# A change to a kernel

A Trainium2 kernel in Tile. Each change is traced through the code before it is run; then its result is given, and at the end why.

## The inputs

From the reference program:

~~~python
D_MODEL = 1024
BATCH = 1
SEQ = 512
DEPTH = 1
DEC_BATCH = 8
DEC_SEQ = 1
PAST_LEN = 1024
PAGE_SIZE = 128
SSM_W = D_MODEL // 2
SSM_GROUP = 16
SSM_GROUPS = SSM_W // SSM_GROUP
SSM_STATE = 64
HEAD_DIM = 64
N_HEADS = (D_MODEL - SSM_W) // HEAD_DIM
KV_HEADS = 2
Q_PER_KV = N_HEADS // KV_HEADS
NSA_W = N_HEADS * HEAD_DIM
MIX_W = SSM_W + NSA_W
KV_W = KV_HEADS * HEAD_DIM
CMP_BLOCK = 32
CMP_STRIDE = 16
CMP_HID = 2 * HEAD_DIM
SLC_BLOCK = 64
TOP_N = 16
N_LOCAL_BLOCKS = 2
WINDOW = 512
Q_BLOCK = 128
ROPE_THETA = 500000.0
ROPE_DIM = HEAD_DIM // 4
RMS_EPS = 1e-6
NEG_INF = -1e30
IN_W = 2 * SSM_W + 2 * NSA_W + 6 * KV_W + 3 * N_HEADS
IN_SPLITS = (SSM_W, 2 * SSM_W, 2 * SSM_W + NSA_W, 2 * SSM_W + 2 * NSA_W, 2 * SSM_W + 2 * NSA_W + 6 * KV_W)
kernel_name = 'hymba_s5_nsa_decode_step'
~~~

The reference program's inputs, by name, type and shape:

~~~text
x_prompt: float32 [1, 512, 1024]
x_sample: float32 [8, 1, 1024]
cache_kv: float32 [1, 80, 128, 4, 2, 64]
cache_win: float32 [1, 8, 512, 2, 2, 64]
state_ssm_re: float32 [1, 8, 32, 64]
state_ssm_im: float32 [1, 8, 32, 64]
page_table: int32 [8, 8]
norm_w: float32 [1, 1024]
w_in: float32 [1, 1024, 2840]
gate_b: float32 [1, 8, 3]
q_norm_w: float32 [1, 64]
k_norm_w: float32 [1, 3, 64]
cmp_pe: float32 [1, 2, 32, 64]
cmp_w1: float32 [1, 2, 2048, 128]
cmp_b1: float32 [1, 2, 128]
cmp_w2: float32 [1, 2, 128, 64]
ssm_lam_re: float32 [1, 32, 64]
ssm_lam_im: float32 [1, 32, 64]
ssm_log_step: float32 [1, 32]
ssm_b_re: float32 [1, 32, 64, 16]
ssm_b_im: float32 [1, 32, 64, 16]
ssm_c_re: float32 [1, 32, 16, 64]
ssm_c_im: float32 [1, 32, 16, 64]
ssm_d: float32 [1, 512]
w_glu: float32 [1, 512, 1024]
w_out: float32 [1, 1024, 1024]
~~~

## The kernel

This version passes the check below. Parts that the changes do not touch are left out, as marked.

~~~python
import math
from contextlib import ExitStack
import concourse.bass as bass
import concourse.tile as tile
from concourse import mybir
from concourse._compat import with_exitstack
F32 = mybir.dt.float32
F32R = mybir.dt.float32r
BF16 = mybir.dt.bfloat16
I32 = mybir.dt.int32
AF = mybir.ActivationFunctionType
ALU = mybir.AluOpType
AX = mybir.AxisListType
AFTER = mybir.DependencyInfo(mybir.DependencyClass.Sync, mybir.DependencyReason.DATA)
PSUM = bass.MemoryType.PSUM
# ... lines 16 to 36 left out
):
    nc = tc.nc
    G, T = nc.gpsimd, nc.tensor
# ... lines 40 to 50 left out
    V, S = PsumFirst(nc.vector), PsumFirst(nc.scalar)
# ... lines 52 to 62 left out
    def pt_(name, cols=1024, dt=F32, parts=128):
        return big.tile([parts, cols], dt, tag="P", name=nm(name), bufs=NP)
# ... lines 65 to 68 left out
    def st(shape, name, dt=F32, bufs=1, tag=None):
        n = nm(name)
        return sm.tile(shape, dt, tag=tag or n, name=n, bufs=bufs)
# ... lines 72 to 80 left out
    def pb(use):
        tag = ROUTE[use]
        return psum.tile([128, 512], F32, tag=tag, name=nm(tag), bufs=BANKS[tag])
# ... lines 84 to 87 left out
        T.matmul(out, ah, bh, start=start, stop=False, skip_group_check=True)
        T.matmul(out, al, bh, start=False, stop=False, skip_group_check=True)
        T.matmul(out, ah, bl, start=False, stop=stop, skip_group_check=True)
# ... lines 91 to 131 left out
        for _ in range(n):
# ... lines 133 to 181 left out
        tiles = []
# ... lines 183 to 224 left out
    def row_table(i):
# ... lines 226 to 230 left out
        if i % 2:
            S.copy(rsT[:, 128 * i - 128:128 * i + 128], pr[0][:, 128 * i - 128:128 * i + 128])
        return (c_,)
    xsT = st([128, 64], "xsT", tag="xsT")
    def sample_scale():
# ... lines 236 to 239 left out
        V.tensor_tensor(xsT.rearrange("p (k n) -> p k n", n=8), p[:, 0:64].rearrange("p (k n) -> p k n", n=8),
                        nwT.unsqueeze(2).to_broadcast([128, 8, 8]), op=ALU.mult)
        return (i_,)
    def sample_split():
        for kp in range(4):
            dst = h3(hTh[kp])[:, :, 512:520]
            p3 = xsT[:, 16 * kp:16 * kp + 16].rearrange("p (k n) -> p k n", n=8)
            S.copy(dst, p3)
            i_ = V.tensor_tensor(h3(hTl[kp])[:, :, 512:520], p3, dst.bitcast(F32), op=ALU.subtract)
# ... lines 249 to 263 left out
    with ExitStack() as s_:
        for i_ in tail:
            s_.enter_context(tc.issue_after(i_.ins))
        Wu.append(prep(256))
    last["x"] = last["split"]
    def chan_mm(W, evac_b, evac_a, first=False):
        A = pb("a")
        if first:
            for k in range(8):
                for c2 in range(2):
                    csl = slice(128 * c2, 128 * c2 + 128)
# ... lines 275 to 278 left out
            for k in range(8):
                for c2 in range(2):
                    csl = slice(128 * c2, 128 * c2 + 128)
# ... lines 282 to 285 left out
        for c2 in range(2):
            csl = slice(128 * c2, 128 * c2 + 128)
# ... lines 288 to 301 left out
    def u_mm(wc, W):
        ts = [k3("uT", 528) for _ in range(2)]
# ... lines 304 to 314 left out
        for c2 in range(2):
# ... lines 316 to 322 left out
            U.append(tv)
# ... lines 324 to 332 left out
    identb = st([128, 128], "identb", BF16)
    with tc.issue_after(last["x"].ins):
        V.tensor_copy(identb, ident)
    identr = st([128, 128], "identr", F32R)
    with tc.issue_after(last["x"].ins):
        V.tensor_copy(identr, ident)
    causb = st([128, 128], "causb", BF16)
    with tc.issue_after(last["x"].ins):
        V.tensor_copy(causb, cst[:, C_CAUS:C_CAUS + 128])
    cmaskb = st([128, 4, 32], "cmaskb", BF16)
    with tc.issue_after(last["x"].ins):
        V.tensor_copy(cmaskb.rearrange("p a b -> p (a b)"), cst[:, C_CMASK:C_CMASK + 128])
    kvt = [big.tile([128, 768], F32, tag="kv", name=f"kvt{i}", bufs=5) for i in range(4)]
    kvs = big.tile([8, 768], F32, tag="kv", name="kvs", bufs=5)
# ... lines 347 to 354 left out
    def put(i, c, src, copy):
        n, kv_, qk_ = rowset(i)
        if c < 2:
            copy(qk_[:, 256 * c:256 * c + 256], src[:, 0:256])
            return
        kd = c - 2
        copy(kv_[:, 256 * kd:256 * kd + 256], src[:, 0:256])
# ... lines 362 to 366 left out
    def qkv_prep(c):
        n = QKV[c][1]
        pz = pb("ph")
        def use(raw, k0, nk):
            for k in range(k0, k0 + nk):
                q = k % 4
                T.matmul(pz[32 * q:32 * q + 8, :n], xsT[:, 8 * k:8 * k + 8], raw[:, k - k0], start=(k < 4), stop=(k >= 4),
                         skip_group_check=True, tile_position=(0, 32 * q))
        W = prep(*QKV[c], use=use)
        zs = k3("zs", n, 8)
        S.copy(zs, pz[0:8, :n])
        for q in range(1, 4):
            V.tensor_tensor(zs, pz[32 * q:32 * q + 8, :n], zs, op=ALU.add)
        put(4, c, zs, S.copy)
        return W
    def qkv_mm(c, W):
        n = QKV[c][1]
        for i in range(4):
            tsl = slice(128 * i, 128 * i + 128)
# ... lines 386 to 393 left out
    with tc.issue_after(last["x"].ins):
        V.tensor_copy(lsb.rearrange("p (a n) -> p a n", n=64), ls.unsqueeze(2).to_broadcast([16, 2, 64]))
# ... lines 396 to 416 left out
    def exp_exact(out, x, n, r):
# ... lines 418 to 420 left out
        V.tensor_scalar(n, n, MAGIC, None, op0=ALU.subtract)
# ... lines 422 to 424 left out
        V.tensor_scalar(n, n, 127.0, 8388608.0, op0=ALU.add, op1=ALU.mult)
# ... lines 426 to 429 left out
        V.scalar_tensor_tensor(out, out, 1.0, pw2.bitcast(F32), op0=ALU.add, op1=ALU.mult)
    exp_exact(dt_, spT[:, 34:50], t1, t2)
    V.tensor_tensor(nr, lr, dt_, op=ALU.mult)
    V.tensor_tensor(ang, li, dt_, op=ALU.mult)
    exp_exact(mag, nr, t1, t2)
    V.tensor_scalar(t2, ang, 1.0 / (2 * pi), MAGIC, op0=ALU.mult, op1=ALU.add)
    V.tensor_scalar(t2, t2, MAGIC, None, op0=ALU.subtract)
# ... lines 437 to 442 left out
    V.tensor_scalar(ur, t1, 1536.0, None, op0=ALU.add)
    V.tensor_scalar(ur, ur, 1536.0, None, op0=ALU.subtract)
    V.tensor_tensor(ui, t1, ur, op=ALU.subtract)
# ... lines 446 to 448 left out
    S.activation(cs, t2, AF.Sin, bias=hpi, scale=-1.0)
# ... lines 450 to 454 left out
    UW = [st([128, 16, NE], "UW", bufs=2, tag="Ssl") for _ in range(2)]
    gk = lambda t: t.rearrange("p (g k) -> p g k", k=NE)
    th_, tn = k2("th", 16 * NE), k2("tn", 16 * NE)
    kb = kk8.unsqueeze(1).to_broadcast([128, 16, NE])
    V.tensor_tensor(gk(th_), ur.unsqueeze(2).to_broadcast([128, 16, NE]), kb, op=ALU.mult)
    V.tensor_scalar(tn, th_, 1.0 / (2 * pi), MAGIC, op0=ALU.mult, op1=ALU.add)
    V.tensor_scalar(tn, tn, MAGIC, None, op0=ALU.subtract)
# ... lines 462 to 464 left out
    V.tensor_tensor(gk(tn), ui.unsqueeze(2).to_broadcast([128, 16, NE]), kb, op=ALU.mult)
    V.tensor_tensor(th_, th_, tn, op=ALU.add)
# ... lines 467 to 469 left out
    S.activation(UW[0].rearrange("p g k -> p (g k)"), tn, AF.Sin, bias=hpi, scale=-1.0)
    V.tensor_tensor(ar, mag, cs, op=ALU.mult)
    V.tensor_tensor(ai, mag, sn, op=ALU.mult)
    V.tensor_tensor(den, lr, lr, op=ALU.mult)
    V.tensor_tensor(t1, li, li, op=ALU.mult)
    V.tensor_tensor(den, den, t1, op=ALU.add)
    V.reciprocal(den, den)
    V.tensor_scalar(nr, ar, 1.0, None, op0=ALU.subtract)
    V.tensor_tensor(t1, nr, lr, op=ALU.mult)
    V.tensor_tensor(t2, ai, li, op=ALU.mult)
    V.tensor_tensor(t1, t1, t2, op=ALU.add)
    V.tensor_tensor(fr, t1, den, op=ALU.mult)
    V.tensor_tensor(t1, ai, lr, op=ALU.mult)
    V.tensor_tensor(t2, nr, li, op=ALU.mult)
    V.tensor_tensor(t1, t1, t2, op=ALU.subtract)
    V.tensor_tensor(fi, t1, den, op=ALU.mult)
    def cmul(eng, orr, oi, xr, xi, yr, yi, s1, s2):
        eng.tensor_tensor(s1, xr, yr, op=ALU.mult)
        eng.tensor_tensor(s2, xi, yi, op=ALU.mult)
        eng.tensor_tensor(orr, s1, s2, op=ALU.subtract)
# ... lines 490 to 499 left out
    bc = lambda t, e, n: t[:, e:e + 1].to_broadcast([128, n, 16])
# ... lines 501 to 503 left out
    V.tensor_tensor(mag8, mag, mag, op=ALU.mult)
    V.tensor_tensor(mag8, mag8, mag8, op=ALU.mult)
    V.tensor_tensor(mag8, mag8, mag8, op=ALU.mult)
    CTr, CTi, CNi = part_of(16, 16), part_of(16, 16), st([128, 16, 16], "CNi", tag="CNi")
    for src, ct_ in ((c_re, CTr), (c_im, CTi)):
# ... lines 509 to 514 left out
        for g2 in range(2):
            S.copy(ct_[64 * g2:64 * g2 + 64], pv[:, :, g2, :])
    V.tensor_scalar(CNi, CTi, -1.0, None, op0=ALU.mult)
    br_t, bi_t = k2("br", 256), k2("bi", 256)
# ... lines 519 to 522 left out
    cmul(V, bbr, bbi, g3(br_t), g3(bi_t), fr.unsqueeze(2).to_broadcast([128, 16, 16]),
         fi.unsqueeze(2).to_broadcast([128, 16, 16]), g3(k2("bs", 256)), g3(k2("bs", 256)))
# ... lines 525 to 542 left out
    with tc.issue_after(last["x"].ins):
        V.tensor_tensor(Dm[96:128].rearrange("p (g c) -> p g c", c=16), Dm[96:128].rearrange("p (g c) -> p g c", c=16),
                        cst[96:128, C_DM:C_DM + 16].unsqueeze(1).to_broadcast([32, 32, 16]), op=ALU.mult)
    def ssm_tables(sq):
        gs = slice(4 * sq, 4 * sq + 4)
        P_ = pt_("P")
# ... lines 549 to 551 left out
        def pw4(t, e0):
            return t[:, e0:e0 + 8, gs].rearrange("p e g -> p g e").unsqueeze(3).to_broadcast([128, 4, 8, 16])
        def c4(t):
            return t[:, gs].unsqueeze(2).to_broadcast([128, 4, 8, 16])
        V.tensor_tensor(v4(pt1), pw4(pwr, 1), c4(bbr), op=ALU.mult)
        V.tensor_tensor(v4(pt2), pw4(pni, 1), c4(bbi), op=ALU.mult)
        V.tensor_tensor(Pr, pt1, pt2, op=ALU.add)
        V.tensor_tensor(v4(pt1), pw4(pwr, 1), c4(bbi), op=ALU.mult)
        V.tensor_tensor(v4(pt2), pw4(pwi, 1), c4(bbr), op=ALU.mult)
        V.tensor_tensor(Pi, pt1, pt2, op=ALU.add)
        for g2 in range(2):
            sl = slice(64 * g2, 64 * g2 + 64)
            S.copy(cb[sl, 0, :, g2, :], CTr[sl, gs])
            S.copy(cb[sl, 1, :, g2, :], CNi[sl, gs])
        WX = pt_("WX")
        for a in range(2):
# ... lines 568 to 570 left out
            S.copy(WX[:, 512 * a:512 * a + 512], p)
        p = pb("tr")
        for a in range(2):
            for gp in range(4):
                T.matmul(p[32 * gp:32 * gp + 32, 0:128], cb[:, a, gp].rearrange("p a c -> p (a c)"),
                         P_[:, 512 * a + 128 * gp:512 * a + 128 * gp + 128], start=(a == 0), stop=(a == 1),
                         skip_group_check=True, tile_position=(0, 32 * gp))
        ktt = k1("ktt")
        S.copy(ktt, p[:, 0:128])
# ... lines 580 to 583 left out
        S.copy(k3_, p[:, :128].rearrange("p (g c) -> p g c", c=16))
# ... lines 585 to 587 left out
        WY = pt_("WY")
        w1_, w2_ = k2("wt"), k2("wt")
        V.tensor_tensor(v4(w1_), pw4(pwr, 0), c4(CTr), op=ALU.mult)
        V.tensor_tensor(v4(w2_), pw4(pni, 0), c4(CTi), op=ALU.mult)
        V.tensor_tensor(WY[:, 0:512], w1_, w2_, op=ALU.add)
        V.tensor_tensor(v4(w1_), pw4(pni, 0), c4(CTr), op=ALU.mult)
        V.tensor_tensor(v4(w2_), pw4(pwr, 0), c4(CNi), op=ALU.mult)
        V.tensor_tensor(WY[:, 512:1024], w1_, w2_, op=ALU.add)
        E = k2("E").rearrange("p (a g k) -> p a g k", a=2, k=64)
        for a in range(2):
            S.copy(E[:, a, :, 0:32], UW[a][:, gs, 0:32])
        es = k2("es").rearrange("p (b a g k) -> p b a g k", b=2, a=2, k=32)
        for b in range(2):
            V.tensor_tensor(es[:, b], E[:, :, :, 0:32], UW[b][:, gs, 32:33].unsqueeze(1).to_broadcast([128, 2, 4, 32]), op=ALU.mult)
        V.tensor_tensor(E[:, 0, :, 32:64], es[:, 0, 0], es[:, 1, 1], op=ALU.subtract)
        V.tensor_tensor(E[:, 1, :, 32:64], es[:, 0, 1], es[:, 1, 0], op=ALU.add)
        return WX, WY, E
    def ssm_run(sq, tabs):
        gs = slice(4 * sq, 4 * sq + 4)
        WX, WY, E = tabs
        S.copy(coef.rearrange("p (g k) -> p g k", k=64)[:, :, 1:64], mag8[:, gs].unsqueeze(2).to_broadcast([128, 4, 63]))
        X = k2("Xc", 576).rearrange("p (a g n) -> p a g n", a=2, n=72)
        for a in range(2):
            p = pb("ac")
            for gp in range(4):
                for g2 in range(2):
                    T.matmul(p[64 * g2:64 * g2 + 64, 72 * gp:72 * gp + 72],
                             WX[:, 512 * a + 128 * gp + 64 * g2:512 * a + 128 * gp + 64 * g2 + 64],
                             U[sq][:, 2 * gp + g2, 8:80], start=(gp == 0), stop=(gp == 3), skip_group_check=True,
                             tile_position=(0, 64 * g2))
            S.copy(X[:, a], p[:, :288].rearrange("p (g n) -> p g n", n=72))
        ga = pt_("ga")
# ... lines 620 to 622 left out
        ebc = lambda a: E[:, a:a + 1].to_broadcast([128, 2, 4, 64])
        V.tensor_tensor(A, X[:, :, :, 0:64], ebc(0), op=ALU.mult)
        V.tensor_tensor(C, X[:, :, :, 0:64], ebc(1), op=ALU.mult)
        V.tensor_tensor(A[:, 0], A[:, 0], C[:, 1], op=ALU.add)
        V.tensor_tensor(A[:, 1], A[:, 1], C[:, 0], op=ALU.subtract)
        TT = pt_("TT")
# ... lines 629 to 632 left out
        V.tensor_tensor(A, B, ebc(0), op=ALU.mult)
        V.tensor_tensor(C, B, ebc(1), op=ALU.mult)
        HB = k2("HB", 584).rearrange("p (a g n) -> p a g n", a=2, n=73)
        S.copy(HB[:, :, :, 0:9], h09[:, :, :, gs].rearrange("p a b g -> p a g b"))
        for a, op in enumerate((ALU.subtract, ALU.add)):
            V.tensor_tensor(HB[:, a, :, 9:73], A[:, a], C[:, 1 - a], op=op)
        S.copy(hfin[:, :, gs], HB[:, :, :, 72])
        S.copy(hs[:, :, :, gs], X[:, :, :, 64:72].rearrange("p a g b -> p a b g"))
        ysb = ga[:, 0:576]
        py = [pb("tr"), pb("tr")]
        for gp in range(4):
            for b in range(2):
                for g2 in range(2):
                    sl = slice(64 * g2, 64 * g2 + 64)
                    for c in range(2):
                        o = 512 * b + 128 * gp + 64 * c
                        T.matmul(py[g2][64 * c:64 * c + 64, 72 * gp:72 * gp + 72], WY[sl, o:o + 64], HB[sl, b, gp, 0:72],
                                 start=(gp == 0 and b == 0), stop=False, skip_group_check=True, tile_position=(64 * g2, 64 * c))
        for gp in range(4):
            for g2 in range(2):
                for c in range(2):
                    T.matmul(py[g2][64 * c:64 * c + 64, 72 * gp:72 * gp + 72], TT[:, 512 * c + 2 * gp + g2:512 * c + 512:8],
                             U[sq][:, 2 * gp + g2, 0:72], start=False, stop=True, skip_group_check=True,
                             tile_position=(0, 64 * c))
        for g2 in range(2):
            S.copy(ysb.rearrange("p (a b n) -> p a b n", b=2, n=72)[:, :, g2, :],
# ... lines 659 to 665 left out
    def ssm_states():
        h1 = k2("h1").rearrange("p (z a b g) -> p z a b g", z=2, a=2, g=16)
        for z, t in enumerate((ar, ai)):
            V.tensor_tensor(h1[:, z], h0, t.unsqueeze(1).unsqueeze(1).to_broadcast([128, 2, 8, 16]), op=ALU.mult)
        V.tensor_tensor(hs, hs, h1[:, 0], op=ALU.add)
        V.tensor_tensor(hs[:, 0], hs[:, 0], h1[:, 1, 1], op=ALU.subtract)
        V.tensor_tensor(hs[:, 1], hs[:, 1], h1[:, 1, 0], op=ALU.add)
        p = pb("tr")
        for part in range(2):
            T.transpose(p[:16, 128 * part:128 * part + 128], hfin[:, part, :], ident)
            T.transpose(p[:, 256 + 128 * part:384 + 128 * part], hs[:, part].rearrange("p b g -> p (b g)"), ident)
# ... lines 677 to 680 left out
        for part, dp, dsm in ((0, sre_p, sre_s), (1, sim_p, sim_s)):
            nc.sync.dma_start(dp[0, 0].rearrange("(a c) n -> a (c n)", c=2), hfo[:, 128 * part:128 * part + 128])
            nc.sync.dma_start(dsm[0].rearrange("b (a c) n -> (b a) (c n)", c=2), hso[:, 128 * part:128 * part + 128])
    def norm_rope(i, keys):
        n, kv_, q_ = rowset(i)
        if keys:
            src = kv_.rearrange("p (k v n) -> p k v n", v=2, n=128)[:, :, 0, :]
            hd, h, sh = src.rearrange("p k (g d) -> p k g d", g=2), 6, (n, 3, 2)
            nw_ = nw4[:n, 1:4].unsqueeze(2).to_broadcast([n, 3, 2, 64])
            e = lambda t: t.rearrange("p (k g) d -> p k g d", g=2)
            bc = lambda t: t.unsqueeze(1).unsqueeze(1).to_broadcast([n, 3, 2, 8])
        else:
            src = q_
            hd, h, sh = src.rearrange("p (h d) -> p h d", d=64), 8, (n, 8)
            nw_ = nw4[:n, 0:1].to_broadcast([n, 8, 64])
            e = lambda t: t
            bc = lambda t: t.unsqueeze(1).to_broadcast([n, 8, 8])
        sq = k3("sq", 64 * h, n)
        S.activation(sq.rearrange("p (k n) -> p k n", n=128) if keys else sq, src, AF.Square)
        V.tensor_tensor(hd, hd, nw_, op=ALU.mult)
        rs = st([n, 14], "rsq", bufs=2, tag=f"rsq{n}")[:, 0:h]
        V.tensor_reduce(rs, sq.rearrange("p (h d) -> p h d", d=64), axis=AX.X, op=ALU.add)
# ... lines 703 to 706 left out
        rb = e(rs.unsqueeze(2)) if keys else rs.unsqueeze(2)
        V.tensor_tensor(hd, hd, rb.to_broadcast([*sh, 64]), op=ALU.mult)
# ... lines 709 to 712 left out
        V.tensor_tensor(x1, r_[0], r_[1], op=ALU.subtract)
# ... lines 714 to 724 left out
    sg = [[ht("sg"), ht("sg")] for _ in range(2)]
    sgv = lambda j, ct: sg[j][ct // 2][:, 512 * (ct % 2):512 * (ct % 2) + 512]
    sgS = [st([128, 4, 8], "sgS") for _ in range(2)]
# ... lines 728 to 732 left out
    def gate_mm(i, W):
        j, wc = i // 2, i % 2
        def evac_b(c2, B):
            V.tensor_tensor(sgv(j, 2 * wc + c2)[:, 256:512], B[:, 0:256], rsT[:, 256:512], op=ALU.mult)
            S.copy(sgS[j][:, 2 * wc + c2], B[:, 256:264])
        def evac_a(A):
            V.tensor_tensor(sg[j][wc].rearrange("p (c n) -> p c n", c=2)[:, :, 0:256], A,
                            rsT[:, 0:256].unsqueeze(1).to_broadcast([128, 2, 256]), op=ALU.mult)
        yield from chan_mm(W, evac_b, evac_a)
    def silu2(z, th):
        S.activation(th, z, AF.Tanh, scale=0.5)
        V.scalar_tensor_tensor(z, th, 1.0, z, op0=ALU.add, op1=ALU.mult)
# ... lines 745 to 758 left out
    def dense():
# ... lines 760 to 787 left out
        Wg.append(gate_prep(1))
# ... lines 789 to 791 left out
        Wg.append(gate_prep(2))
# ... lines 793 to 796 left out
        Wg.append(gate_prep(3))
        norm_rope(2, False)
        norm_rope(3, False)
        yield 1
        run(gate_mm(2, Wg[2]))
        yield 1
        run(gate_mm(3, Wg[3]))
    u_mm(0, Wu[0])
    merge((dense(), 10), (ssm_all(), 12))
    QB = st([128, 4, 2, 32], "QB", tag="CNi")
    V.memset(QB, 0.0)
    KN = st([128, 2, 8], "KN")
    p = pb("tr")
    qsv = k3("qsv", 512, 8).rearrange("p (r g d) -> p r g d", r=4, g=2)
    V.tensor_copy(qsv, qsr.rearrange("p (g r d) -> p r g d", g=2, d=64))
    for r in range(4):
        T.transpose(p[:, 8 * r:8 * r + 8], qsv[:, r].rearrange("p g d -> p (g d)"), ident[:8, :8])
    for kd in range(2):
        T.transpose(p[:, 32 + 8 * kd:40 + 8 * kd], kvs[:, 256 * (kd + 1):256 * (kd + 1) + 128], ident[:8, :8])
    qv = p[:, 0:32].rearrange("p (r a b) -> p a b r", r=4, b=2)
    for g in range(2):
        for b2 in range(2):
            V.tensor_copy(QB[64 * g:64 * g + 64, :, b2, 4 * g:4 * g + 4], qv[64 * g:64 * g + 64, :, b2, :])
# ... lines 820 to 833 stand in the diff
            S.copy(ks[:, kd, :, 0], kz)
# ... lines 835 to 842 stand in the diff
            p = pb("qk")
            for kd in range(2):
                for a in range(2):
                    T.transpose(p[:, 256 * a + 128 * kd:256 * a + 128 * kd + 128].bitcast(F32R),
                                ks[:, kd, g, a].rearrange("p e d -> p (e d)"), identr)
            for a in range(2):
                S.copy(KTv(g, a)[:, :, 128 * i:128 * i + 128],
                              p[:, 256 * a:256 * a + 256].rearrange("p (k n) -> p k n", n=128))
            yield 1
    yTh, yTl, wg = [], [], []
    mixS = st([128, 8, 8], "mixS", tag="xsT")
    def load_y():
        for q in range(4):
            raw = k2("yT", 520)
            nc.sync.dma_start(raw, scr_y[128 * q:128 * q + 128])
            if q % 2 == 0:
                yTh.append(ht("yTh", 1040, F32R))
                yTl.append(ht("yTl", 1040, F32R))
            sl = slice(520 * (q % 2), 520 * (q % 2) + 520)
            split(yTh[q // 2][:, sl], yTl[q // 2][:, sl], raw)
    def glu_prep(ct):
        raw, hi, lo = pt_("wg"), ht("wgh", 1024, F32R), ht("wgl", 1024, F32R)
        rv = raw.rearrange("p (k a n) -> p k a n", a=2, n=128)
# ... lines 866 to 870 left out
    def glu(ct, hi, lo):
        y = lambda t, k, a, n: t[k // 2][:, 520 * (k % 2) + a:520 * (k % 2) + a + n]
        nat = sgv(0, ct).rearrange("p (k t) -> p t k", t=8)
        for n, t0 in ((264, 0), (256, 4)):
            A = [None, None]
            bank = pb("glu")
            for a in (1, 0):
                if n == 264 and a == 0:
                    bank = pb("glu")
                A[a] = bank[:, 256 * a:256 * a + 256] if n == 256 else bank[:, 0:264]
                for k in range(4):
                    wsl = slice(256 * k + 128 * a, 256 * k + 128 * a + 128)
# ... lines 883 to 893 left out
    def load_w1(tile_):
        r = [[tile_("W1r") for _ in range(2)] for _ in range(2)]
# ... lines 896 to 906 left out
    def gelu2(out, pin, n, bias):
        xb, x2 = k3("gx"), k3("gx2")
        for kd in range(2):
            S.activation(xb[:, n * kd:n * kd + n], pin(kd), AF.Identity, bias=bias[:, kd:kd + 1])
        xx, yy = xb[:, :2 * n], x2[:, :2 * n]
        S.activation(yy, xx, AF.Square)
        V.tensor_scalar(yy, yy, 0.044715, 1.0, op0=ALU.mult, op1=ALU.add)
        V.tensor_tensor(yy, yy, xx, op=ALU.mult)
        S.activation(yy, yy, AF.Tanh, scale=GC)
        V.scalar_tensor_tensor(out, yy, 1.0, xx, op0=ALU.add, op1=ALU.mult)
    kcT = st([128, 2, 2, 32], "kcT", F32R)
    vbd = st([128, 2, 4, 64], "vbd", tag="Dm")
    W1h = [[None] * 2 for _ in range(2)]
    W1l = [[None] * 2 for _ in range(2)]
    def compress_prompt():
# ... lines 922 to 930 left out
        XPv = [k2("XP", 528).rearrange("p (j n) -> p j n", n=66) for _ in range(2)]
        for kd in range(2):
            V.tensor_copy(XPv[kd][:, :, 64:66], peT[:, 16 * kd:16 * kd + 16].rearrange("p (a j) -> p j a", j=8))
        ch = pt_("ch")
# ... lines 935 to 945 left out
        for kd in range(2):
            for jp in range(8):
                for a in range(2):
                    for c in range(2):
                        o = 128 * jp + 64 * c
                        T.matmul(ph[64 * c:64 * c + 64, 65 * kd:65 * kd + 65], W1r[kd][a][:, o:o + 64], XPv[kd][:, jp, a:a + 65],
                                 start=(kd == 0 and jp == 0 and a == 0), stop=(jp == 7 and a == 1), skip_group_check=True,
                                 tile_position=(0, 64 * c))
# ... lines 954 to 957 left out
        V.memset(vbd, 0.0)
        pk = pb("cmp")
        for e in range(2):
            T.matmul(pk[64 * e:64 * e + 64, 0:64], w2[:, 0, :], hidp[:, 0:64], start=True, stop=True, tile_position=(0, 64 * e))
        kcs = k1("kcs", 64)
        S.mul(kcs, pk[:, 0:64], 0.5)
        V.tensor_copy(kcT[:, :, 0, :], kcs.rearrange("p (g c) -> p g c", g=2))
        V.tensor_tensor(kcT[:, :, 1, :], kcs.rearrange("p (g c) -> p g c", g=2), kcT[:, :, 0, :].bitcast(F32), op=ALU.subtract)
        pk = pb("cmp")
        for r in range(4):
            for g in range(2):
                T.matmul(pk[32 * r:32 * r + 32, 64 * g:64 * g + 64], hidp[:, 64 + 32 * g:64 + 32 * g + 32], w2[:, 1, :],
                         start=(g == 0), stop=(g == 1), skip_group_check=True, tile_position=(0, 32 * r))
        for r in range(4):
            sl = slice(32 * r, 32 * r + 32)
            S.mul(vbd[sl, :, r, :], pk[sl, 0:128].rearrange("p (g d) -> p g d", g=2), 0.5)
        yield 1
    sg4 = [t.rearrange("p (r n) -> p r n", n=512) for t in sg[1]]
    after_qk, after_pv = [], []
    def attention(i):
        n = 128 * (i + 1)
        qsl = slice(128 * i, 128 * i + 128)
        den_ = st([128, 3, 8], "den", bufs=2, tag="den")
        cf = st([128, 8, 3], "cf", bufs=2, tag="cf")
# ... lines 982 to 989 stand in the diff
        V.tensor_reduce(pcs, pc.rearrange("p (h a c) -> p h c a", a=2, c=32), axis=AX.X, op=ALU.add)
        mxc = st([128, 8], "mxc", bufs=2, tag="mxc")
        V.tensor_reduce(mxc, pcs, axis=AX.X, op=ALU.max)
        V.tensor_tensor(pcs, pcs, mxc.unsqueeze(2).to_broadcast([128, 8, 32]), op=ALU.subtract)
        S.activation(pcs, pcs, AF.Exp)
        V.tensor_reduce(den_[:, 0, :], pcs, axis=AX.X, op=ALU.add)
        pcT = k2("pcT", 256)
        def gated(g, oT):
            hs_ = slice(4 * g, 4 * g + 4)
            cg = cf[:, hs_, :]
            V.reciprocal(den_[:, :, hs_], den_[:, :, hs_])
            V.tensor_tensor(cg, gates[:, i, :].rearrange("p (h k) -> p h k", k=3)[:, hs_], den_.rearrange("p k h -> p h k")[:, hs_],
                            op=ALU.mult)
            if i == 0:
                V.tensor_scalar(cg[:, :, 0:1], cg[:, :, 0:1], cst[:, C_OK:C_OK + 1], None, op0=ALU.mult)
            p2 = pb("p2")
            for r in range(4):
                T.transpose(p2[:, 128 * r:128 * r + 128], oT[:, 128 * r:128 * r + 128], ident)
            pcv = pb("pcv")
            T.matmul(pcv[:, 0:256], pcT[:, 128 * g:128 * g + 128], vbd[:, g].rearrange("p r d -> p (r d)"), start=True, stop=True)
            tt = k2("tt").rearrange("p (r b d) -> p r b d", b=2, d=64)
            V.tensor_tensor(tt, p2.rearrange("p (r b d) -> p r b d", b=2, d=64),
                            cg[:, :, 1:3].unsqueeze(3).to_broadcast([128, 4, 2, 64]), op=ALU.mult)
            ov = onorm.rearrange("p (r g d) -> p r g d", g=2, d=64)[:, :, g, :]
            V.tensor_tensor(ov, pcv[:, 0:256].rearrange("p (r d) -> p r d", d=64),
                            cg[:, :, 0:1].to_broadcast([128, 4, 64]), op=ALU.mult)
            G.tensor_tensor(ov, ov, tt[:, :, 0, :], op=ALU.add)
            G.tensor_tensor(ov, ov, tt[:, :, 1, :], op=ALU.add)
            if g == 1:
                after_pv.append(mixed)
        def mixed():
            p = pb("mixed")
            for r in range(4):
                T.transpose(p[:, 128 * r:128 * r + 128], onorm[:, 128 * r:128 * r + 128], ident)
            for hf in range(2):
                o = sg4[hf][:, :, qsl]
                V.scalar_tensor_tensor(o, p[:, 256 * hf:256 * hf + 256].rearrange("p (r n) -> p r n", n=128), 0.5, o,
# ... lines 1027 to 1050 stand in the diff
                else:
                    wg.append(glu_prep(0))
            if g == 0:
                p = pb("pcT")
                for g_ in range(2):
                    T.transpose(p[:, 128 * g_:128 * g_ + 128], pcs[:, 4 * g_:4 * g_ + 4].rearrange("p r c -> p (r c)"), ident)
                S.copy(pcT, p[:, 0:256])
            if after_qk:
                after_qk.pop()()
                yield 1
            po = pb("po")
            behind = []
            for kt in range(i + 2):
                if kt <= i:
                    pTs = []
                    for br in range(2):
                        p = pb("pT")
                        for r in range(4):
                            T.transpose(p[:, 128 * r:128 * r + 128], P[r][:, br, 128 * kt:128 * kt + 128], ident)
                        pT = k2("pT")
                        pTs.append((pT, S.copy(pT, p)))
                    behind.append(pTs)
                if kt:
                    with tc.high_priority():
                        for br in range(2):
                            c0 = 256 * (1 + br) + 128 + 64 * g
                            mm = T.matmul(po[64 * br:64 * br + 64, :], kvt[kt - 1][:, c0:c0 + 64], behind[kt - 1][br][0],
                                          start=(kt == 1), stop=(kt == i + 1), tile_position=(0, 64 * br))
                            if br == 0:
# ... lines 1080 to 1083 left out
            last["att"] = S.copy(oT, po)
            while after_pv:
                after_pv.pop()()
            after_qk.append(lambda g=g, oT=oT: gated(g, oT))
# ... lines 1088 to 1092 left out
    def sample_setup():
        pn = pb("cmp")
        for pr_ in range(4):
            for b2 in range(2):
                T.matmul(pn[32 * b2:32 * b2 + 32, 2 * pr_:2 * pr_ + 2], QB[:, pr_, b2, :], KN[:, :, 2 * pr_ + b2], start=True,
                         stop=True, skip_group_check=True, tile_position=(0, 32 * b2))
        V.tensor_copy(snew, pn[0:64, 0:8])
        pg = pb("cmp")
        for pr_ in range(4):
            T.matmul(pg[0:64, 24 * pr_:24 * pr_ + 24], cst[:8, C_OHBT + 64 * pr_:C_OHBT + 64 * pr_ + 64], gates[:8, 4, :],
                     start=True, stop=True, skip_group_check=True)
        grow = k1("grow", 96, 64).rearrange("p (a k h) -> p a k h", k=3, h=8)
        V.tensor_tensor(grow, pg[0:64, 0:96].rearrange("p (a h k) -> p a k h", h=8, k=3),
                        cst[:64, C_OHH:C_OHH + 8].unsqueeze(1).unsqueeze(1).to_broadcast([64, 4, 3, 8]), op=ALU.mult)
        V.tensor_reduce(gr3, grow, axis=AX.X, op=ALU.add)
# ... lines 1108 to 1112 left out
        for kd in range(2):
            for n_ in ("h", "l"):
                XT[kd, n_] = st([128, 2, 258], "XT", F32R, tag="U", bufs=4)
                with tc.issue_after(last["nr"].ins):
                    V.memset(XT[kd, n_][:, :, 256:258].bitcast(F32), 0.0)
    def gather_pair(pr_, out):
        Vs = [ht("Vs") for _ in range(2)]
        Vs = [t.rearrange("p (j n) -> p j n", n=128) for t in Vs]
        Ssl = st([128, 513], "Ssl", bufs=2, tag="Ssl")
# ... lines 1122 to 1128 left out
        def load(jq):
            pk2 = pb("gpk")
            gts[jq] = []
            for b2 in range(2):
                gt_ = ld("kvg")
                G.indirect_dma_start(out=gt_, out_offset=None, in_=ckv,
                                     in_offset=bass.IndirectOffsetOnAxis(ap=idx[:, 2 * pr_ + b2, jq:jq + 1], axis=0))
# ... lines 1136 to 1143 left out
                gts[jq].append(xr_)
            kT = k2("kT")
            kTs.append((kT, (S.copy if jq % 2 else V.tensor_copy)(kT, pk2)))
        def transposed(jq, kd):
# ... lines 1148 to 1154 left out
            S.copy(xh[:, :, 0:256], p3)
            V.tensor_tensor(xl[:, :, 0:256], p3, xh[:, :, 0:256].bitcast(F32), op=ALU.subtract)
        def scores(jq):
            pS1 = pb("gs")
            with tc.high_priority():
                for j in range(2):
                    for b2 in range(2):
                        o = 64 * j + 32 * b2
                        mm = T.matmul(pS1[o:o + 32, 0:256], QB[:, pr_, b2, :], kTs[jq - 1 + j][0][:, 256 * b2:256 * b2 + 256],
                                      start=True, stop=True, skip_group_check=True, tile_position=(0, o))
# ... lines 1165 to 1167 left out
        def products(jq, kd):
            xh, xl = XT[kd, "h"], XT[kd, "l"]
            for part in range(3):
                for e in range(2):
                    wsl = slice(128 * (4 * e + jq), 128 * (4 * e + jq) + 128)
                    for a in range(2):
                        T.matmul(ph3[:, kd], (W1l if part == 1 else W1h)[kd][a][:, wsl], (xl if part == 2 else xh)[:, e, a:a + 256],
                                 start=(jq == 0 and kd == 0 and part == 0 and e == 0 and a == 0),
                                 stop=(jq == 3 and part == 2 and e == 1 and a == 1), skip_group_check=True)
                if part:
# ... lines 1178 to 1193 left out
    def window_scores(pr_, out):
# ... lines 1195 to 1199 left out
        Swn = st([128, 257], "Swn", bufs=1, tag="h0")
        kTs = []
        for b2 in range(2):
# ... lines 1203 to 1206 left out
            S.copy(kT, p)
            kTs.append(kT)
        pw = pb("win")
        for a in range(2):
            for b2 in range(2):
                o = 64 * a + 32 * b2
                T.matmul(pw[o:o + 32, 0:256], QB[:, pr_, b2, :], kTs[b2][:, 256 * a:256 * a + 256], start=True, stop=True,
                         skip_group_check=True, tile_position=(0, o))
# ... lines 1215 to 1220 left out
    def finish_pair(pr_, gat, win):
        (Vs, Ssl, hid), (Swn, wv) = gat, win
        rmx = st([64, 3], "rmx", bufs=2, tag="rmx")
        rden = st([64, 3], "rden", bufs=2, tag="rden")
        pk = pb("fin")
        for g in range(2):
            T.matmul(pk[64 * g:64 * g + 64, 0:128], w2[:, 0, :], hid[:, 128 * g:128 * g + 128], start=True, stop=True,
                     tile_position=(0, 64 * g))
# ... lines 1229 to 1232 left out
        for b2 in range(2):
            T.matmul(pk[32 * b2:32 * b2 + 32, 0:63], QB[:, pr_, b2, :], kc[:, 64 * b2:64 * b2 + 63], start=True, stop=True,
                     skip_group_check=True, tile_position=(0, 32 * b2))
        V.tensor_reduce(rmx[:, 0:1], pk[0:64, 0:63], axis=AX.X, op=ALU.max, negate=True)
        Scm = k1("Scm", 64, 64)
        V.memset(Scm[:, 63:64], 0.0)
        S.activation(Scm[:, 0:63], pk[0:64, 0:63], AF.Exp, bias=rmx[:, 0:1], accum_out=rden[:, 0:1])
        yield 1
        pk = pb("fin")
        for g in range(2):
            T.matmul(pk[:, 64 * g:64 * g + 64], hid[:, 256 + 128 * g:256 + 128 * g + 128], w2[:, 1, :],
                     start=(g == 0), stop=(g == 1), skip_group_check=True)
# ... lines 1245 to 1252 left out
        rc0 = st([64, 1], "rc0", bufs=2, tag="rc0")
        V.reciprocal(rc0, rden[:, 0:1])
        V.tensor_scalar(pcn, Scm, rc0, None, op0=ALU.mult)
        pi_ = pb("fin")
        for a in range(2):
            T.matmul(pi_[64 * a:64 * a + 64, 0:64], cst[:64, C_GRP:C_GRP + 64], pcn, start=True, stop=True,
                     skip_group_check=True, tile_position=(0, 64 * a))
        pim = k1("pim", 64)
        S.copy(pim, pi_[:, 0:64])
# ... lines 1262 to 1265 left out
        V.tensor_reduce(imp, pim.rearrange("p (b j) -> p b j", j=4), axis=AX.X, op=ALU.add)
        V.tensor_tensor(imp[:, 1:16], imp[:, 1:16], pim.rearrange("p (b j) -> p b j", j=4)[:, 0:15, 3], op=ALU.add)
        V.tensor_reduce(mn[:, 0:1], imp[:, 1:15], axis=AX.X, op=ALU.min)
# ... lines 1269 to 1271 left out
        V.tensor_reduce(mn[:, 1:2], tie, axis=AX.X, op=ALU.max)
# ... lines 1273 to 1275 left out
        V.tensor_tensor(s4, s4, tie.unsqueeze(1).unsqueeze(3).to_broadcast([128, 4, 16, 8]), op=ALU.add)
        nmx, sm_ = [st([128, 2], "nmx", bufs=4, tag="nmx") for _ in range(2)]
        V.tensor_reduce(nmx[:, 0:1], Ssl, axis=AX.X, op=ALU.max, negate=True)
        V.tensor_reduce(nmx[:, 1:2], Swn, axis=AX.X, op=ALU.max, negate=True)
# ... lines 1280 to 1282 left out
        S.activation(Ssl, Ssl, AF.Exp, bias=nmx[:, 0:1], accum_out=sm_[:, 0:1])
        S.activation(Swn, Swn, AF.Exp, bias=nmx[:, 1:2], accum_out=sm_[:, 1:2])
        V.tensor_copy(rden[:, 1:3], sm_[64:128])
        V.tensor_tensor(rden[:, 1:3], rden[:, 1:3], sm_[0:64], op=ALU.add)
        en = st([64, 2], "en", bufs=2, tag="en")
        V.tensor_copy(en[:, 0:1], Ssl[0:64, 512:513])
        V.tensor_copy(en[:, 1:2], Swn[0:64, 256:257])
        rc = st([64, 3], "rc", bufs=2, tag="rc")
# ... lines 1291 to 1294 left out
        V.tensor_tensor(pnw_, cst[:64, C_OHB + 8 * pr_:C_OHB + 8 * pr_ + 8].unsqueeze(1).to_broadcast([64, 2, 8]),
                        en.unsqueeze(2).to_broadcast([64, 2, 8]), op=ALU.mult)
# ... lines 1297 to 1307 left out
        S.copy(pT0, p)
# ... lines 1309 to 1315 left out
        S.copy(pT1[:, 0:320], p[:, 0:320])
# ... lines 1317 to 1319 left out
        todo = [[] for _ in range(4)]
        for b2 in range(2):
            for j in range(8):
                o = 128 * (2 * (j // 4) + j % 2) + 64 * (j // 2 % 2) + 32 * b2
                todo[2 * b2 + j % 2].append((pT0[:, o:o + 32], Vs[b2][:, j]))
            for r in range(4):
                o = 128 * (r % 2) + 64 * (r // 2) + 32 * b2
                todo[2 * b2 + r % 2].append((pT1[:, o:o + 32], wv[:, b2, r]))
            todo[2 * b2].append((pT1[:, 256 + 32 * b2:288 + 32 * b2], vc))
            for kd in range(2):
                c0, o = 384 + 256 * kd, 320 + 64 * kd + 32 * b2
                todo[2 * b2 + 1].append((pT1[0:8, o:o + 32], kvs[:, c0:c0 + 128]))
        for j in range(8):
            for q in range(4):
                if j < len(todo[q]):
                    T.matmul(pO[32 * q:32 * q + 32, 0:128], todo[q][j][0], todo[q][j][1], start=(j == 0), stop=(j == len(todo[q]) - 1),
                             skip_group_check=True, tile_position=(0, 32 * q))
        Osb = k1("Osb")
        S.copy(Osb, pO[:, 0:128])
# ... lines 1339 to 1341 left out
        for g in range(2):
            sl = slice(64 * g, 64 * g + 64)
            bs = slice(2 * pr_, 2 * pr_ + 2)
# ... lines 1345 to 1354 left out
    ys = pt_("ys", 1024, F32, 8)
    def wo_load(q):
        W = [None] * 2
        for half in (1, 0):
            raw = pt_("wo") if q < 2 else ld("wo")
# ... lines 1360 to 1364 left out
    def wo_sample(q, W):
        pz = pb("ph")
        for half in range(2):
            raw = W[half][2]
            for k4 in range(4):
                T.matmul(pz[32 * k4:32 * k4 + 8, 0:256], mixS[:, 4 * half + k4], raw[:, 256 * k4:256 * k4 + 256], start=(half == 0),
                         stop=(half == 1), skip_group_check=True, tile_position=(0, 32 * k4))
# ... lines 1372 to 1374 left out
    def wo_mm(q, W, i2):
        sl = slice(256 * q, 256 * q + 256)
        parts = 2 if (q, i2) == (3, 1) else 1
        n = 2 // parts
        for h in range(parts):
            i0 = 2 * i2 + h
            rows = slice(128 * i0, 128 * (i0 + n))
            acc = pb("wo")[:, 0:256 * n]
            xr = k2("xr", 256 * n).rearrange("p (i n) -> p i n", i=n)
            nc.sync.dma_start(xr, x_prompt[0, rows, sl].rearrange("(i p) n -> p i n", p=128))
            for b in range(n):
                i = i0 + b
                for kn, k in enumerate((4, 5, 6, 7, 0, 1, 2, 3)):
                    msl = slice(512 * (k % 2) + 128 * i, 512 * (k % 2) + 128 * i + 128)
                    wsl = slice(256 * (k % 4), 256 * (k % 4) + 256)
# ... lines 1390 to 1392 left out
            nc.sync.dma_start(y_prompt[0, rows, sl].rearrange("(i p) n -> p i n", p=128), xr)
# ... lines 1394 to 1406 left out
    gat, win = [[] for _ in range(4)], [[] for _ in range(4)]
    def sample_pair(pr_):
        g = gather_pair(pr_, gat[pr_])
        f = finish_pair(pr_ - 1, gat[pr_ - 1], win[pr_ - 1]) if pr_ else iter(())
        for i_, _ in enumerate(g):
# ... lines 1412 to 1417 left out
    def prompt():
# ... lines 1419 to 1429 left out
        for i in range(4):
            if i < 3:
                wg.append(glu_prep(i + 1))
# ... lines 1433 to 1451 left out
    for q in range(4):
        wo_sample(q, W[q])
        if q < 2:
            W.append(wo_load(q + 2))
# ... lines 1456 to 1499 left out
def kernel(**inputs):
# ... lines 1501 to 1507 left out
    for name, a in [(n, inputs[n]) for n in _INS] + [("constants", _constants())]:
        a = _np.ascontiguousarray(a)
        arrays[f"in_{name}_dram"] = a
        args.append(nc.dram_tensor(f"in_{name}_dram", a.shape, _mybir.dt.from_np(a.dtype), kind="ExternalInput").ap())
    for i, (shape, dtype) in enumerate(_OUTS):
        dt = _mybir.dt.from_np(_np.dtype(dtype))
        args.append(nc.dram_tensor(f"out_{i}_dram", shape, dt, kind="ExternalOutput").ap())
# ... lines 1515 to 1518 left out
~~~

## The check

Each version is built for the chip and then run in the instruction-level simulator with its race detector on. The run must end, and the outputs must be finite and agree with the reference within bounds. A version can fail by a data race, a semaphore race, a deadlock, NaN or inf, wrong values, a read of memory that it has not written, or a refusal by the build. The simulator fills memory that was never written with NaN and refuses most reads of bytes that still belong to an earlier tile. Tile gives a tile its slot at its first write; tiles of one tag take their slots in the order in which the code first writes them, while other ready work may be reordered; a deadlock over slots is found when the kernel is built. The race detector takes semaphore waits and drains, with what follows from them, as order. Queue order serves between TensorE's matmuls and transposes, except in the row-tile case below; on another engine it does not order a compute instruction's write after an earlier compute instruction's read, whatever the distance. It also counts as data races, when nothing orders them, two engines on one PSUM bank and 32-partition quadrant, reads included; two matmuls from different row tiles of one tiling mode into one bank and quadrant; and two Pool instructions in which different Q7 cores both read or both write the same 16 partitions, the cores being counted from each operand's start partition. A wait on an engine's compute instruction covers its earlier compute instructions. Most reads of SBUF or PSUM bytes last written under another tensor's name are refused, padding included.

## Change 1, to the kernel above

~~~diff
--- before.py
+++ after.py
@@ -820,14 +820,13 @@
     V.tensor_copy(KN.rearrange("p k b -> p (k b)"), p[:, 32:48])
     QT = [[ht("QT", 1024, F32R) for _ in range(2)] for _ in range(2)]
     KT = [[ht("KT", 1024, F32R) for _ in range(2)] for _ in range(2)]
-    QTv = lambda g, r: QT[g][r // 2][:, 512 * (r % 2):512 * (r % 2) + 512]
+    QTv = lambda g, r, a: QT[g][a][64 * (r % 2):64 * (r % 2) + 64, 512 * (r // 2):512 * (r // 2) + 512]
     KTv = lambda g, a: KT[g][a].rearrange("p (k n) -> p k n", k=2)
     def qk_tile(i):
         _, kv_, q_ = rowset(i)
-        qs = pt_("qs", 1024, F32R).rearrange("p (h a d) -> p h a d", a=2, d=64)
-        qh = q_.rearrange("p (h d) -> p h d", d=64)
-        S.copy(qs[:, :, 0, :], qh)
-        V.tensor_tensor(qs[:, :, 1, :], qh, qs[:, :, 0, :].bitcast(F32), op=ALU.subtract)
+        qs = pt_("qs", 1024, F32R)
+        S.copy(qs[:, 0:512], q_)
+        V.tensor_tensor(qs[:, 512:1024], q_, qs[:, 0:512].bitcast(F32), op=ALU.subtract)
         ks = pt_("ks", 1024, F32R).rearrange("p (k g a e d) -> p k g a e d", k=2, g=2, a=2, d=64)
         for kd in range(2):
             kz = kv_[:, 256 * kd + 256:256 * kd + 384].rearrange("p (g d) -> p g d", g=2).unsqueeze(2).to_broadcast([128, 2, 2, 64])
@@ -835,8 +834,10 @@
             V.tensor_tensor(ks[:, kd, :, 1], kz, ks[:, kd, :, 0].bitcast(F32), op=ALU.subtract)
         for g in range(2):
             p = pb("qk")
-            for r in range(4):
-                T.transpose(p[:, 128 * r:128 * r + 128].bitcast(F32R), qs[:, 4 * g + r].rearrange("p a d -> p (a d)"), identr)
+            for a in range(2):
+                for h in range(2):
+                    o = 512 * a + 256 * g + 128 * h
+                    T.transpose(p[:, 256 * a + 128 * h:256 * a + 128 * h + 128].bitcast(F32R), qs[:, o:o + 128], identr)
             for hf in range(2):
                 S.copy(QT[g][hf].rearrange("p (h n) -> p h n", n=512)[:, :, 128 * i:128 * i + 128],
                        p[:, 256 * hf:256 * hf + 256].rearrange("p (h n) -> p h n", n=128))
@@ -982,8 +983,13 @@
         onorm = k2("onorm")
         pc = pb("pc")
         pc4 = pc.rearrange("p (h a c) -> p h a c", a=2, c=32)
-        for h in range(8):
-            T.matmul(pc4[:, h], QTv(h // 4, h % 4)[:, qsl], kcT[:, h // 4], start=(h == 0), stop=False, skip_group_check=True)
+        for h in range(0, 8, 2):
+            for a in range(2):
+                for e in range(2):
+                    g, r, rows = h // 4, h % 4 + e, slice(64 * e, 64 * e + 64)
+                    T.matmul(pc4[:, h + e] if a == 0 else pc4[:, h + e, 0], QTv(g, r, a)[:, qsl],
+                             kcT[rows, g] if a == 0 else kcT[rows, g, 0], start=(h == 0 and a == 0 and e == 0), stop=False,
+                             skip_group_check=True, tile_position=(64 * e, 0))
         T.matmul(pc4[:, :, 0], identb, cmaskb[:, i:i + 1, :].to_broadcast([128, 8, 32]), start=False, stop=True,
                  skip_group_check=True)
         pcs = k2("pcs", 256).rearrange("p (h c) -> p h c", c=32)
@@ -1027,24 +1033,31 @@
                                        op0=ALU.mult, op1=ALU.mult)
         for g in range(2):
             P = []
-            for r in range(4):
-                mx = st([128, 2], "mx", bufs=4, tag="mx")
-                pS = []
+            for h in range(2):
+                mx = [st([128, 2], "mx", bufs=4, tag="mx") for _ in range(2)]
+                prv = [pt_("P").rearrange("p (b n) -> p b n", b=2) for _ in range(2)]
                 for brs in ([slice(0, 2)] if n <= 256 else [slice(0, 1), slice(1, 2)]):
                     m = brs.stop - brs.start
-                    bank = pb("S").rearrange("p (b n) -> p b n", b=m)[:, :, :n]
-                    for a in range(2):
-                        T.matmul(bank, QTv(g, r)[:, qsl], KTv(g, a)[:, brs, :n], start=(a == 0), stop=False, skip_group_check=True)
-                    T.matmul(bank[:, :, n - 128:n], identb, causb.unsqueeze(1).to_broadcast([128, m, 128]), start=False, stop=True,
-                             skip_group_check=True)
-                    pS += [bank[:, b] for b in range(m)]
-                    V.tensor_reduce(mx[:, brs], bank, axis=AX.X, op=ALU.max, negate=True)
-                prv = pt_("P").rearrange("p (b n) -> p b n", b=2)
-                for br in range(2):
-                    S.activation(prv[:, br, :n], pS[br], AF.Exp, bias=mx[:, br:br + 1],
-                                 accum_out=den_[:, 1 + br, 4 * g + r:4 * g + r + 1])
-                P.append(prv)
-                yield 1
+                    banks = [pb("S").rearrange("p (b n) -> p b n", b=m)[:, :, :n] for _ in range(2)]
+                    with tc.high_priority():
+                        for part in range(3):
+                            for e in range(2):
+                                T.matmul(banks[e], QTv(g, 2 * h + e, int(part == 1))[:, qsl],
+                                         KTv(g, int(part == 2))[64 * e:64 * e + 64, brs, :n], start=(part == 0), stop=False,
+                                         skip_group_check=True, tile_position=(64 * e, 0))
+                    for e in range(2):
+                        T.matmul(banks[e][:, :, n - 128:n], identb, causb.unsqueeze(1).to_broadcast([128, m, 128]), start=False,
+                                 stop=True, skip_group_check=True)
+                    for e in range(2):
+                        V.tensor_reduce(mx[e][:, brs], banks[e], axis=AX.X, op=ALU.max, negate=True)
+                        for br in range(brs.start, brs.stop):
+                            o = 4 * g + 2 * h + e
+                            S.activation(prv[e][:, br, :n], banks[e][:, br - brs.start], AF.Exp, bias=mx[e][:, br:br + 1],
+                                         accum_out=den_[:, 1 + br, o:o + 1])
+                    yield 1
+                if n <= 256:
+                    yield 1
+                P += prv
             if i == 3:
                 if g == 0:
                     load_y()
~~~

### Trace

1. The hunks in order.
- Hunk 1: `QTv` gains the argument `a` and now selects 64 partitions; `qs` (tag "P") becomes a flat hi half and lo half.
- Hunk 2: the Q transposes into `pb("qk")` are reindexed by `a` and `h`; the copies into `QT[g][hf]` stay.
- Hunk 3: the `pc` matmuls, one bank from `pb("pc")`, become 16 matmuls with K=64 at `tile_position=(64 * e, 0)`.
- Hunk 4: the score loop handles heads in pairs, with two `mx`, two `prv` and two `pb("S")` banks, three parts under `tc.high_priority()`, and moved yields.

2. Is `qs` fully written before the transposes? `S.copy(qs[:, 0:512], q_)` writes hi and the subtract writes `qs[:, 512:1024]`. `q_` is 8 heads × 64 = 512 columns, as `src.rearrange("p (h d) -> p h d", d=64), 8` shows. The offset `o = 512 * a + 256 * g + 128 * h` runs from 0 to 512 + 256 + 128 = 896, ending at 1024. Every byte read has a writer under the name `qs`.

3. Does `QTv` match the new layout? For g=1, a=0, h=1: o = 384, columns 384:512, heads 6 and 7. After the transpose, head 6 lies on partitions 0:64 and head 7 on 64:128, in `p[:, 128:256]`. The copy with hf=0 puts `p[:, 0:256]` into `QT[1][0]` as (h, n), so h=1 lands at columns 512 + 128i. `QTv(1, 3, 0)` is `QT[1][0][64:128, 512:1024]`, head 4 + 3 = 7, hi. The index `hf` now means `a`, and `p[:, 256 * a:...]` agrees with `p[:, 256 * hf:...]`. The layout is consistent.

4. Are the K operands valid on 64 partitions? `kz` is broadcast over `e` by `to_broadcast([128, 2, 2, 64])`, so `ks[:, kd, g, a]` as "(e d)" holds the same key twice, and `KTv(g, a)` carries it on both partition halves. `kcT` comes from `pk[64 * e:64 * e + 64, 0:64]`, written for e=0 and e=1 with identical operands. So `kcT[rows, g]` and `KTv(...)[64 * e:64 * e + 64]` hold the right values and start on the same partition as `QTv`, which equals the row in `tile_position`.

5. The values of `pc`. For a=0 the matmul gives Qhi·[khi, klo] into `pc4[:, h + e]`, 64 columns. For a=1 it gives Qlo·khi into `pc4[:, h + e, 0]`, 32 columns. The first matmul has `start=True` and an output of 128 partitions (`qsl` is 128 wide). The Trainium skill, "PSUM — Partial Sum Buffer", states that such a matmul clears the written-bits of the whole bank on the quadrants it writes, and that later matmuls overwrite where the bit is clear and add where it is set. The a=0 writes therefore overwrite, the a=1 writes add, and the mask adds onto `pc4[:, :, 0]`. Only the lo·lo term is dropped, which is of second order. Executed in program order, the sum is right.

6. Which bank and row tile does each `pc` matmul use? `pc = pb("pc")` is one `[128, 512]` F32 tile, 2 KiB per partition, one bank. The loop by hand:
- h=0, a=0, e=0: row tile 0, columns 0:64, partitions 0:128.
- h=0, a=0, e=1: row tile 64, columns 64:128, partitions 0:128.
- h=0, a=1, e=0: row tile 0, columns 0:32.
- h=4, a=0, e=1: row tile 64, columns 320:384.
- h=6, a=1, e=1: row tile 64, columns 448:480.
All 16 have K=64 and M=128, so they share one tiling mode, and all write the four quadrants of the same bank. The row tile alternates on every instruction.

7. Is anything ordering the e=0 matmul against the e=1 matmul? The loop holds only `T.matmul`; no wait, drain or manual dependency stands between them. Tile gives two TensorE instructions on one bank queue order only, and leaves it to the kernel to give each row tile its own PSUM tile. The check states that queue order serves between TensorE instructions except across row tiles, and counts two matmuls from different row tiles of one mode into one bank and quadrant as a data race. The same PSUM page warns that disjoint columns do not help and that different row tiles may not use one bank at once. An input wait does not separate them: both read `QT[0][0]` and `kcT`, produced on ScalarE and VectorE, and such a wait says nothing about the first matmul having finished. The old loop used K=128 and a single row tile. The passing code separates row tiles by bank in `py = [pb("tr"), pb("tr")]` with `py[g2]` and `tile_position=(64 * g2, 64 * c)`; hunk 3 does not. The second matmul of `attention(0)` conflicts with the first on every schedule.

8. Does hunk 4 have the same fault? `banks[e]` is a separate `pb("S")` tile per `e`, and `tile_position=(64 * e, 0)` follows the same `e`. Both tiles are live together, so they occupy different banks. The causal matmul with `identb` has K=128, another tiling mode. Within one trip the row tiles are kept apart by `banks[e]`. When a bank is reused, the new tile's first write follows the release of the old one, which depends on the reduce and activation that waited for the earlier matmuls.

9. Values in hunk 4. part 0 is Qhi·Khi with `start=True`, part 1 is Qlo·Khi, part 2 is Qhi·Klo. For i=0: n=128, m=2, each bank view is 2 × 128 of 2 × 256 columns. For i=1: n=256, 512 columns, a full bank. For i=3: n=512, m=1, two trips over `brs`, and `br - brs.start` is 0. `o = 4 * g + 2 * h + e` covers 0 to 7, and `P += prv` keeps heads in order r = 0 to 3. `mx[e][:, br]` is written by the reduce before the activation reads it.

10. Slots. For n > 256 the old code held two "S" banks before its activations; the new code holds two and frees both within the trip. The matmuls interleave `banks[0]` and `banks[1]`, so two slots are needed; `ROUTE` and `BANKS` are left out, so sharing with other uses is not traced. `mx` has `bufs=4` with two live per `h`. Four "P" tiles per `g` are held as before, and `prv[0]` is first written before `prv[1]`. The yields per `g` remain four: 2 × (1 + 1) for n ≤ 256 and 2 × 2 otherwise.

11. Operand legality. F32R operands of 64 partitions start at 0 or 64, a multiple of 32 matching the tile position; outputs stay within 512 columns. The Trainium skill does not say whether float32r matmuls permit row tiling, so a refusal by the build stays possible but is not shown by any printed line.

12. Weighing. Layout, values and first writes close in steps 2 to 5 and 9, and hunk 4 separates row tiles by bank. The fault of step 7 is certain on every schedule once the kernel builds: row tiles 0 and 64 write the one `pc` bank with queue order only. A build refusal or a slot deadlock is possible only through unseen lines. The forecast is a data race, a PSUM bank conflict at the first pair of `pc` matmuls in `attention(0)`.

Verdict before the run: it fails with a data race (chance of passing: 6 in 100).

### Result

The version failed with a data race.

~~~text
PsumBankConflict: PSUM bank conflict (core 0): PE WRITE(a470_3262) and the earlier PE WRITE(a470_3262) both use PSUM bank 5, partitions 0-31, and nothing orders them: the earlier instruction is PE instruction #1755 and engine PE is only synchronized with PE instructions through #1726. PSUM collision: two Tensor Engine matmuls from different row tiles (stationary operands at SBUF partitions 0 and 64, tiling mode 64x128) write the same PSUM bank quadrant (partitions 0-127 and 0-127) without ordering. The PE array runs different row tiles of one tiling mode concurrently; on trn2 this is NRT error 1004 (PSUM_COLLISION) at 4 or more fp32 columns per matmul and silently wrong sums at 1-2 columns.
Prior Instruction I-3263 :  PE Matmult out=[dt.float32@a470_3262_set:[[512, 128], [1, 64]]] in=[dt.float32r@kcT370_2756_set:[[128, 64], [1, 64]], dt.float32r@QT358_2742_set:[[1024, 64], [1, 128]]] start_tensor_calc=True stop_tensor_calc=False tile_size=(64, 128) tile_position=(0, 0) 
Current Instruction I-3264 :  PE Matmult out=[dt.float32@a470_3262_set+64:[[512, 128], [1, 64]]] in=[dt.float32r@kcT370_2756_set+8192:[[128, 64], [1, 64]], dt.float32r@QT358_2742_set+65536:[[1024, 64], [1, 128]]] start_tensor_calc=False stop_tensor_calc=False tile_size=(64, 128) tile_position=(64, 0) 
~~~

## Trying a fix

Step 7 found this fault: I-3263 and I-3264 are its h=0, a=0 pair, tile positions (0, 0) and (64, 0), both writing a470_3262, the `pc` tile, in bank 5; PE is synchronized only through #1726, before #1755. Each row tile needs its own bank, as `banks[e]` gives.

~~~diff
--- before.py
+++ after.py
@@ -982,17 +982,18 @@
         cf = st([128, 8, 3], "cf", bufs=2, tag="cf")
         onorm = k2("onorm")
-        pc = pb("pc")
-        pc4 = pc.rearrange("p (h a c) -> p h a c", a=2, c=32)
+        pc4 = [pb("S")[:, 0:256].rearrange("p (h a c) -> p h a c", a=2, c=32) for _ in range(2)]
         for h in range(0, 8, 2):
             for a in range(2):
                 for e in range(2):
                     g, r, rows = h // 4, h % 4 + e, slice(64 * e, 64 * e + 64)
-                    T.matmul(pc4[:, h + e] if a == 0 else pc4[:, h + e, 0], QTv(g, r, a)[:, qsl],
-                             kcT[rows, g] if a == 0 else kcT[rows, g, 0], start=(h == 0 and a == 0 and e == 0), stop=False,
+                    T.matmul(pc4[e][:, h // 2] if a == 0 else pc4[e][:, h // 2, 0], QTv(g, r, a)[:, qsl],
+                             kcT[rows, g] if a == 0 else kcT[rows, g, 0], start=(h == 0 and a == 0), stop=False,
                              skip_group_check=True, tile_position=(64 * e, 0))
-        T.matmul(pc4[:, :, 0], identb, cmaskb[:, i:i + 1, :].to_broadcast([128, 8, 32]), start=False, stop=True,
-                 skip_group_check=True)
+        for e in range(2):
+            T.matmul(pc4[e][:, :, 0], identb, cmaskb[:, i:i + 1, :].to_broadcast([128, 4, 32]), start=False, stop=True,
+                     skip_group_check=True)
         pcs = k2("pcs", 256).rearrange("p (h c) -> p h c", c=32)
-        V.tensor_reduce(pcs, pc.rearrange("p (h a c) -> p h c a", a=2, c=32), axis=AX.X, op=ALU.add)
+        for e in range(2):
+            V.tensor_reduce(pcs[:, e:8:2], pc4[e].rearrange("p h a c -> p h c a"), axis=AX.X, op=ALU.add)
         mxc = st([128, 8], "mxc", bufs=2, tag="mxc")
         V.tensor_reduce(mxc, pcs, axis=AX.X, op=ALU.max)
~~~

Each row tile now fills its own bank with four heads, 256 columns, and starts it once; the mask has K=128, and each reduce puts its heads at every second row of `pcs`. Two "S" tiles are live together, which hunk 4 already demands, so no larger count is asked of that tag. The remaining risks are a changed schedule, a slot deadlock through the unseen `ROUTE` and `BANKS`, and a fault in hunk 4 that the first one hid. A pass is more likely than not. Chance of passing: 77 in 100.

The patched version passed the check.

The run confirms that the race is gone and that two "S" tiles for `pc` cause no slot deadlock. The patched version was not run on a chip. The patch cures the fault: each row tile writes its own bank, with no order added. It gives up the single mask matmul and the single reduce, now two of each. A bank per row tile is one way to keep the rule and not the only one: a wait between the row tiles would also order their writes. The heads of `pcs` lie along the free dimension, so `pcs[:, e:8:2]` takes every second head there, not every second partition. No run tested hunk 4 alone, and no other printed place needs mending.

## Why change 1 failed

The deciding rule is in the message and in the Trainium skill, "PSUM — Partial Sum Buffer", which agree: different row tiles of one tiling mode may not write one bank and quadrant unordered. The old loop contracted over 128 partitions in a single row tile, so queue order protected it.

By that page a chip is harmed too: error 1004 at 4 or more fp32 columns, and the reported matmuls write 64 (not run).

The trace in hindsight. Step 7 decided it, using the bank and row-tile count of step 6, and step 12 named the reported pair.

Step 2 took the width of `q_` from `norm_rope`, since `rowset` is left out. Step 10 left `ROUTE` and `BANKS` untraced. Step 8 leaned on Tile's slot release for bank reuse.

The runs settle the doubts of steps 10 and 11 for the build: no slot deadlock was found, and float32r matmuls with `tile_size=(64, 128)` were accepted. The patched version keeps the score loop with `banks[e]` unchanged, so steps 8 and 9 hold in the simulator; on a chip, not run. The trace named no second fault, and the runs showed none.

To carry over. When matmuls use different row tiles of one tiling mode, as after a K=128 matmul is split through `tile_position`, check at every site that no two row tiles write the same PSUM bank and quadrant without a wait or an explicit drain that orders them. A PSUM tile for each row tile, each with its own `start`, satisfies this with no wait. Disjoint columns of one bank and TensorE queue order do not separate row tiles.
